# A change to a kernel

A Trainium2 kernel in raw Bass. Each change is traced through the code before it is run; then its result is given, and at the end why.

## The inputs

From the reference program:

~~~python
D_MODEL = 2048
BATCH = 1
SEQ = 256
DEPTH = 1
DEC_BATCH = 8
DEC_SEQ = 4
PAST_LEN = 2048
PAGE_SIZE = 128
SSM_EXPAND = 2
D_INNER = SSM_EXPAND * D_MODEL
HEAD_DIM = 64
SSM_HEADS = D_INNER // HEAD_DIM
N_GROUPS = 8
HEADS_PER_GROUP = SSM_HEADS // N_GROUPS
D_STATE = 128
CONV_WIDTH = 4
CONV_DIM = D_INNER + 2 * N_GROUPS * D_STATE
CHUNK = 128
S5_WIDTH = D_MODEL
S5_GROUP = 16
S5_GROUPS = S5_WIDTH // S5_GROUP
S5_STATE = 64
D_FF = ((8 * D_MODEL // 3 + 255) // 256) * 256
EPS = 1e-6
OFF_XBC = D_INNER
OFF_DT = OFF_XBC + CONV_DIM
OFF_U = OFF_DT + SSM_HEADS
OFF_GA = OFF_U + S5_WIDTH
OFF_GB = OFF_GA + D_MODEL
IN_DIM = OFF_GB + D_MODEL
kernel_name = 'hybrid_ssd_s5_gated_decoder_step'
~~~

The reference program's inputs, by name, type and shape:

~~~text
x_prompt: float32 [1, 256, 2048]
x_sample: float32 [8, 4, 2048]
state_ssm: float32 [1, 8, 64, 64, 128]
state_conv: float32 [1, 8, 3, 6144]
state_s5_re: float32 [1, 8, 128, 64]
state_s5_im: float32 [1, 8, 128, 64]
norm_mix_pre: float32 [1, 2048]
norm_mix_post: float32 [1, 2048]
norm_ffn_pre: float32 [1, 2048]
norm_ffn_post: float32 [1, 2048]
w_in: float32 [1, 2048, 16448]
conv_w: float32 [1, 4, 6144]
conv_b: float32 [1, 6144]
dt_bias: float32 [1, 64]
a_log: float32 [1, 64]
d_ssm: float32 [1, 64]
norm_ssm: float32 [1, 4096]
w_ssm_out: float32 [1, 4096, 2048]
s5_lambda_re: float32 [1, 128, 64]
s5_lambda_im: float32 [1, 128, 64]
s5_log_dt: float32 [1, 128]
s5_b_re: float32 [1, 128, 64, 16]
s5_b_im: float32 [1, 128, 64, 16]
s5_c_re: float32 [1, 128, 16, 64]
s5_c_im: float32 [1, 128, 16, 64]
s5_d: float32 [1, 2048]
w_glu: float32 [1, 2048, 4096]
w_out: float32 [1, 2048, 2048]
w_ffn_up: float32 [1, 2048, 11264]
w_ffn_down: float32 [1, 5632, 2048]
~~~

## The kernel

This version passes the check below. Parts that the changes do not touch are left out, as marked.

~~~python
from contextlib import ExitStack
import numpy as np
import concourse.bass as bass
from concourse import mybir
F32 = mybir.dt.float32
F32R = mybir.dt.float32r
ALU = mybir.AluOpType
ACT = mybir.ActivationFunctionType
ds = bass.ds
P = 128
D_MODEL = 2048
SEQ = 256
DB = 8
DL = 4
T = SEQ + DB * DL
TOK = [(0, 128), (128, 128), (256, 32)]
# ... lines 17 to 19 left out
NG = 8
HG = HEADS // NG
NS = 128
# ... lines 23 to 27 left out
D_FF = 5632
EPS = 1e-6
OFF_XBC = D_INNER
OFF_B = OFF_XBC + D_INNER
# ... lines 32 to 35 left out
KT = D_MODEL // P
# ... lines 37 to 39 left out
FT = D_FF // P
XR = 3 + SEQ + DB * (3 + DL)
XO = XR - 3
PAIRS = S5G // 2
NK = T // DL
PB = 8
# ... lines 46 to 55 left out
C_TAIL = C_IT1 + 28 * 7
C_GATE = C_TAIL + 20
C_GLU = C_GATE + 64
C_OUT = C_GLU + 64
C_UP = C_OUT + 32
# ... lines 61 to 80 left out
SHARED = {
# ... lines 82 to 86 left out
    'tbd_zero': ('dec_raw', 1), 'bbar_ready': ('a_exp', 1), 'u2_landed': ('x_landed', 48),
    'skip_landed': ('params_landed', 192), 's5_states_turned': ('x_rms', 2), 's5_states_ready': ('x_rstd', 2),
# ... lines 89 to 105 stand in the diff
NAMES = ['x_prompt', 'x_sample', 'state_ssm', 'state_conv', 'state_s5_re', 'state_s5_im',
         'norm_mix_pre', 'norm_mix_post', 'norm_ffn_pre', 'norm_ffn_post', 'w_in', 'conv_w', 'conv_b',
# ... lines 108 to 110 left out
OUTS = [('y_prompt', (1, SEQ, D_MODEL)), ('y_sample', (DB, DL, D_MODEL)),
# ... lines 112 to 123 left out
def build(nc, a, o):
    w_in = a['w_in'][0]
    w_ssm_out = a['w_ssm_out'][0]
    w_glu = a['w_glu'][0]
# ... lines 128 to 135 stand in the diff
    u_dram = nc.dram_tensor("u_scratch", (D_MODEL, DL * NK), F32, kind="Internal").ap()
    y5_dram = nc.dram_tensor("y5_scratch", (D_MODEL, DL * NK), F32, kind="Internal").ap()
    base = 16512
    top = nc.sbuf_usable_end
    used = {}
    def sb(name, shape, dt, at):
        n = 4
        for s in shape[1:]:
            n *= s
        end = (at + n + 31) // 32 * 32
        assert end <= top, (name, end, top)
        used[name] = (at, end)
        return nc.alloc_sbuf_tensor_at(name, list(shape), dt, offset=at), end
    at = base
    ident, at = sb("ident", [P, P], F32, at)
    ones, at = sb("ones", [P, P], F32, at)
    tri, at = sb("tri", [P, P], F32, at)
    btri, at = sb("btri", [32, 32], F32, at)
    bones, at = sb("bones", [32, 32], F32, at)
    bmask, at = sb("bmask", [96, DB], F32, at)
    eps1, at = sb("eps1", [P, 4], F32, at)
    sel, at = sb("sel", [P, 32], F32, at)
# ... lines 158 to 164 stand in the diff
    gcv, at = sb("gcv", [P, 5, 6], F32, at)
    gnv, at = sb("gnv", [P, 2, 4], F32, at)
    rstd, at = sb("rstd", [P, T], F32, at)
    sst, at = sb("sst", [P, T], F32, at)
    raw, at = sb("raw", [P, RING, 1024], F32, at)
    ring_raw_at = used["raw"][0]
    w_hi, at = sb("w_hi", [P, RING, 1024], F32R, at)
    w_lo, at = sb("w_lo", [P, RING, 1024], F32R, at)
    h_at = at
    h_hi, at = sb("h_hi", [P, KT, T], F32R, at)
    h_lo, at = sb("h_lo", [P, KT, T], F32R, at)
    free_at = at
    N_PRE, N_POST, N_FPRE, N_FPOST, V_CB, V_CW, V_NS, V_D5 = 0, 16, 32, 48, 64, 112, 304, 336
    ya, at = sb("ya", [P, KT, T], F32, at)
    ya_end = at
    y_hi, at = sb("y_hi", [P, 4, T], F32R, at)
    y_lo, at = sb("y_lo", [P, 4, T], F32R, at)
    craw, at = sb("craw", [P, 2, XR + 1], F32, at)
    cacc, at = sb("cacc", [P, 2, XO], F32, at)
    hist, at = sb("hist", [P, 6, 24], F32, at)
    cnew, at = sb("cnew", [P, 6, 27], F32, at)
    xc, at = sb("xc", [P, 2, 6, T], F32, at)
    zs, at = sb("zs", [P, 2, 4, T], F32, at)
    ssd_at = at
    xdt, at = sb("xdt", [P, 3, 512], F32, at)
    xw, at = sb("xw", [P, 4, 512], F32, at)
    btok, at = sb("btok", [P, 3, NS], F32, at)
    bm, at = sb("bm", [96, DB, NS], F32R, at)
    xws, _ = sb("xws", [96, 512], F32R, used["xw"][0] + 2 * 2048)
    bst, _ = sb("bst", [96, NS], F32R, used["btok"][0] + 2 * 4 * NS)
    cbm, at = sb("cbm", [P, T], F32, at)
    abc, at = sb("abc", [P, HG, T], F32, at)
    ee, at = sb("ee", [P, 4, 160], F32, at)
    ht, at = sb("ht", [P, 512], F32, at)
    offe, at = sb("offe", [P, 512], F32, at)
    yb, at = sb("yb", [P, 4, T], F32, at)
    h0, at = sb("h0", [P, 4, 4, NS], F32, at)
    h0t, at = sb("h0t", [P, 2, 512], F32, at)
    cst, _ = sb("cst", [24, 768], F32, used["h0t"][0])
    cout, at = sb("cout", [27, 768], F32, at)
    pout, at = sb("pout", [P, 512], F32, at)
    cth = craw[:, :, 3:3 + XO]
    th = craw[:, :, 3:3 + T]
    at = ssd_at
    xnat, at = sb("xnat", [P, 3, D_MODEL], F32, at)
    xts, at = sb("xts", [P, 3, T], F32, at)
    hf, at = sb("hf", [P, 3, T], F32, at)
    vraw, at = sb("vraw", [P, 4, P], F32, at)
    rowv, at = sb("rowv", [P, 3, HEADS], F32, at)
    dw, at = sb("dw", [P, 7, 3 * HEADS], F32, at)
    sx, at = sb("sx", [P, 4], F32, at)
    dtT, at = sb("dtT", [HEADS, T], F32, at)
    acsT, at = sb("acsT", [HEADS, T], F32, at)
    eacT, at = sb("eacT", [HEADS, T - P], F32, at)
    x_sq, _ = sb("x_sq", [P, D_MODEL], F32, h_at)
    at = used["ya"][0]
    qbd, at = sb("qbd", [P, 2, PB, P], F32, at)
    qbd2, at = sb("qbd2", [P, 2, PB, P], F32, at)
    pw5, at = sb("pw5", [P, 2, PB, P], F32, at)
    tm5, at = sb("tm5", [P, 2, 512], F32, at)
    en5, at = sb("en5", [P, 9, 2, PAIRS], F32, at)
    assert at <= used["xc"][0]
    x_at = used["xc"][0]
    u2, _ = sb("u2", [P, PAIRS, NK], F32, x_at)
    bbt, _ = sb("bbt", [P, 3, PAIRS, S5C], F32, x_at)
    uo, _ = sb("uo", [P, 2, T], F32, used["u2"][1] - 2 * T * 4)
    assert used["uo"][0] >= used["zs"][0] and used["uo"][1] <= used["zs"][0] + 4 * T * 4
    gs5, at = sb("gs5", [P, PAIRS, S5C], F32, used["u2"][1])
    sh5, at = sb("sh5", [P, 3, P], F32, at)
    bb5, at = sb("bb5", [P, 2, PAIRS, S5C], F32, at)
    assert used["bb5"][0] >= used["xdt"][0] and at <= used["xws"][0]
    ct5, at = sb("ct5", [P, 2, PAIRS, S5C], F32, at)
    pq5, at = sb("pq5", [P, 2, DL, PAIRS], F32, at)
    gth, at = sb("gth", [P, 2, T], F32, at)
    st5, at = sb("st5", [P, 72, 2, PAIRS], F32, top // 32 * 32 - 72 * 2 * PAIRS * 4)
    assert used["st5"][0] >= used["gth"][1] and used["gth"][1] >= used["abc"][0]
    cn5, at = sb("cn5", [P, 2, 8, P], F32, used["gth"][1])
    assert at <= used["abc"][1]
    sn5, at = sb("sn5", [PAIRS, 2, DB, P], F32, used["st5"][1] - 2 * DB * P * 4)
    assert used["sn5"][0] >= used["h0t"][0]
    pr5, at = sb("pr5", [P, 14, PAIRS], F32, used["craw"][0])
    ln5, at = sb("ln5", [PAIRS, 3, P], F32, at)
    ldt, at = sb("ldt", [PAIRS, 2], F32, at)
    assert used["ln5"][0] >= used["cacc"][0] and at <= used["cnew"][0]
    scr5, _ = sb("scr5", [P, 2, 2 * PAIRS], F32, used["cm"][0])
    rt5, _ = sb("rt5", [P, 2, P], F32, used["cm"][0])
    po5, at = sb("po5", [P, 2, DL, PAIRS], F32, used["tokv"][0])
    a4x, at = sb("a4x", [P, 2, PAIRS], F32, at)
    lam, at = sb("lam", [P, 3, PAIRS], F32, at)
    assert at <= used["tokv"][1]
    dd5, _ = sb("dd5", [P, PAIRS, S5C], F32, used["bb5"][0])
    tbd, _ = sb("tbd", [P, 2, PB, P], F32, used["pw5"][0])
    fin5, at = sb("fin5", [P, 2, 9, PAIRS], F32, used["ct5"][0])
    tmf, at = sb("tmf", [P, 9, PAIRS], F32, at)
    assert at <= used["ct5"][1]
    fo5, at = sb("fo5", [PAIRS, 18, P], F32, used["tbd"][0])
    assert at <= used["en5"][0]
    yt5, _ = sb("yt5", [P, KT, T], F32, used["u2"][0])
    gsq, at = sb("gsq", [P, 2, T], F32, used["bb5"][0])
    gar, at = sb("gar", [P, 2, T], F32, at)
    assert at <= used["bb5"][1]
    v_hi, at = sb("v_hi", [P, KT, T], F32R, used["st5"][0])
    v_lo, at = sb("v_lo", [P, KT, T], F32R, at)
    mixb, at = sb("mixb", [P, 4, 3, T], F32, used["ya"][0])
# ... lines 269 to 286 stand in the diff
        s0, s1, s2, s3 = side
        sems = {}
        def sem(name):
            name, _ = SHARED.get(name, (name, 0))
            if name not in sems:
                sems[name] = ctx.enter_context(nc.semaphore(name))
            return sems[name]
# ... lines 294 to 300 stand in the diff
        freed = sem("acc_freed")
        def reach(name, v):
            return sem(name), v + SHARED.get(name, (name, 0))[1]
        def wait(eng, name, v):
            if not isinstance(v, int) or v > 0:
                eng.wait_ge(*reach(name, v))
# ... lines 307 to 321 left out
        def _(sp):
            for c, (t0, n) in enumerate(TOK[:2]):
                sp.dma_start(xnat[:, c, :], a['x_prompt'][0, t0:t0 + n, :]).then_inc(sem("x_landed"), 16)
            sp.dma_start(xnat[0:32, 2, :], a['x_sample'].rearrange("b t d -> (b t) d")).then_inc(sem("x_landed"), 16)
            def load(c, q, slot, src, n=1024, two=False):
                if not isinstance(c, int) or c >= RING:
                    sp.wait_ge(lo_ready, c - (RING - 1))
                dst = raw[:, slot, 0:n]
                if two:
                    dst = dst.rearrange("p (t s n) -> p t s n", t=n // 256, s=2)
                    halves = [(dst[:, :, k, :], src[:, :, k, :]) for k in range(2)]
                else:
                    dst = dst.rearrange("p (t n) -> p t n", n=src.shape[-1])
                    halves = [(dst[:, 0:2], src[:, 0:2]), (dst[:, 2:], src[:, 2:])]
                for to, of in halves:
                    sp.dma_start(to, of).then_inc(landed[slot], 16)
            def rows(w, kc):
                return w[kc * 512:(kc + 1) * 512, :].rearrange("(t p) n -> p t n", p=P)
            def rows2(w, kc):
                return w[kc * 512:(kc + 1) * 512, :].rearrange("(t p) (s n) -> p t s n", p=P, s=2)
# ... lines 342 to 357 left out
                sp.wait_ge(sem("conv_rows_ready"), n + 1)
# ... lines 359 to 538 left out
            with sp.Fori(1, 4) as i:
                for b in range(4):
                    glu_chunks(i * 4 + b)
                    if b == 0:
                        sp.wait_ge(*reach("merged", i * 4 - 4))
                        mix_load(i * 4 - 1, 3)
                    else:
                        sp.wait_ge(*reach("merged", i * 4 + (b - 4)))
# ... lines 547 to 583 stand in the diff
            for m, v in ((ident, 0.0), (ones, 1.0), (tri, 1.0), (btri, 1.0), (bones, 1.0), (bmask, 1.0), (sh5, None)):
# ... lines 585 to 587 left out
            pool.affine_select(out=ident[:, :], in_=ident[:, :], compare_op=ALU.not_equal, fill=1.0,
# ... lines 589 to 636 left out
        def _(act):
            copy = lambda out, in_, **k: nc.scalar.activation(out, in_, ACT.Copy, **k)
# ... lines 639 to 646 left out
            for k, nm in enumerate(('dt_bias', 'a_log', 'd_ssm')):
                act.dma_start(rowv[:, k, :], a[nm].to_broadcast([P, HEADS])).then_inc(pl, 16)
            act.wait_ge(sem("x_landed"), 48)
            for c, (t0, n) in enumerate(TOK):
                wait(act, "x_squared", c)
                nc.scalar.activation(x_sq[0:n, :], xnat[0:n, c, :], ACT.Square, accum_out=sx[0:n, c:c + 1]).then_inc(sem("x_squared"), 1)
            act.wait_ge(sem("x_squared"), 3)
            act.wait_ge(sem("masks_made"), 26)
            nc.scalar.activation(sx[:, 0:2], sx[:, 0:2], ACT.Sqrt, scale=1.0 / D_MODEL, bias=eps1[:, 0:1]).then_inc(sem("x_rms"), 1)
            nc.scalar.activation(sx[0:32, 2:3], sx[0:32, 2:3], ACT.Sqrt, scale=1.0 / D_MODEL, bias=eps1[0:32, 0:1]).then_inc(sem("x_rms"), 1)
            act.wait_ge(sem("x_rstd_spread"), 1)
            copy(rstd[:, :], s3[:, 0:T]).then_inc(sem("rstd_copied"), 1)
# ... lines 659 to 669 stand in the diff
            act.wait_ge(sem("h_scaled"), KT)
            copy(h_hi[:, KT - 1, :], hf[:, (KT - 1) % 3, :]).then_inc(sem("h_rounded"), 1)
            def split(c, q, slot, n=1024):
                act.wait_ge(landed[slot], q * 32 + 32)
                if not isinstance(c, int) or c >= RING:
                    act.wait_ge(multiplied, c - (RING - 1))
                copy(w_hi[:, slot, 0:n], raw[:, slot, 0:n]).then_inc(hi_ready, 1)
            def split_at(g, t):
                split(chunk_at(g, t) + LEAD, quarter(g, t + LEAD), (t + LEAD) % 4)
            def conv_in(k, n, c_last, par):
                act.wait_ge(multiplied, c_last + 1)
# ... lines 681 to 685 left out
                src = acc_of(par, 8 + k // 2)[k % 2]
# ... lines 687 to 691 left out
                act.wait_ge(sem("conv_vectors"), n + 1)
                nc.scalar.activation(cacc[:, b, :], craw[:, b, 0:XO], ACT.Identity, bias=gcv[:, 0, k:k + 1],
                                     scale=gcv[:, 1, k:k + 1]).then_inc(sem("conv_tap0"), 1)
# ... lines 695 to 715 left out
                        act.wait_ge(sem("b_turned"), g + 1)
# ... lines 717 to 719 left out
                        copy(bst[32:64, :], s0[0:32, 256:384]).then_inc(sem("btok_ready"), 1)
                    if t == 5:
                        act.wait_ge(sem("xw_ready"), g * 4 + 4)
# ... lines 723 to 725 left out
                        act.wait_ge(sem("ht_ready"), g + 1)
# ... lines 727 to 739 left out
                        act.wait_ge(sem("y_gated"), g + 1)
# ... lines 741 to 743 left out
                            copy(y_hi[:, i, :], yb[:, i, :], scale=gnv[:, 0, i:i + 1]).then_inc(sem("y_rounded"), 1)
# ... lines 745 to 749 left out
                        act.wait_ge(sem("history_turned"), n + 1)
# ... lines 751 to 766 left out
                        copy(cout[:, 512:768], s3[0:27, 0:256]).then_inc(sem("conv_rows_ready"), 1)
# ... lines 768 to 782 left out
            act.wait_ge(sem("acs_turned"), 1)
            copy(acsT[:, :], s1[0:HEADS, 0:T]).then_inc(sem("acs_copied"), 1)
            nc.scalar.activation(eacT[:, :], s1[0:HEADS, P:T], ACT.Exp).then_inc(sem("acs_copied"), 1)
            act.wait_ge(sem("acs_copied"), 2)
# ... lines 787 to 817 left out
            def norm(k, scale, eps, summed=None):
                act.wait_ge(*reach(*(summed or ("squares_summed", min(k, 3)))))
                act.activation(rstd[:, :], s0[:, 0:T], ACT.Sqrt, scale=scale, bias=eps1[:, eps:eps + 1]).then_inc(sem("rms_ready"), 1)
            def splits(k, c0, t):
                act_c = k * 4 + (c0 + t + LEAD)
                split(act_c, k + (c0 + t + LEAD) // 4, (t + LEAD) % 4)
# ... lines 824 to 830 left out
                    act.wait_ge(sem("heads_ready"), NG)
# ... lines 832 to 917 left out
                    copy(v_hi[:, feature_tile(i), :], yt5[:, i, :]).then_inc(sem("v_rounded"), 1)
# ... lines 919 to 968 left out
            def glu(k, b):
# ... lines 970 to 973 left out
                nc.scalar.activation(gl[:, b, 0, :], acc[2 * ((129 + b) % 2) + 1][:, 0:T], ACT.Tanh, scale=0.25).then_inc(sem("glu_tanh"), 1)
                act.wait_ge(*reach("glu_summed", k + 1))
                copy(mg_hi[:, ds(k, 1), :].rearrange("p o t -> p (o t)"), gl[:, b, 1, :]).then_inc(sem("glu_rounded"), 1)
# ... lines 977 to 979 left out
            with act.Fori(1, 8) as i:
                glu(i * 2, 0)
                glu(i * 2 + 1, 1)
            def squared(k, b, c_last, s_sq, s_sum, sq, base_og):
                for m in range(2):
# ... lines 985 to 1017 stand in the diff
                up(i * 2, 0)
                up(i * 2 + 1, 1)
            def down(k, b, last=False):
                for t in range(12):
                    tt = t + LEAD
                    if last and tt >= 12:
# ... lines 1024 to 1029 stand in the diff
            with act.Fori(1, 3) as i:
                down(i * 2, 0)
# ... lines 1032 to 1042 stand in the diff
            def split(c, slot, n=1024):
                dve.wait_ge(hi_ready, c + 1)
                tt(w_lo[:, slot, 0:n], raw[:, slot, 0:n], w_hi[:, slot, 0:n].bitcast(F32), ALU.subtract).then_inc(lo_ready, 1)
# ... lines 1046 to 1065 left out
                    dve.wait_ge(sem("xT_copied"), i + 1)
                    wait(dve, "h_ready", i - 2)
                    stt(hf[:, i % 3, :], xts[:, i % 3, :], vec[:, N_PRE + i:N_PRE + i + 1], rstd[:, :],
                        ALU.mult, ALU.mult).then_inc(sem("h_scaled"), 1)
# ... lines 1070 to 1285 left out
            dve.tensor_copy(tokv[:, ACS:ACS + 2, :], s2[:, 0:128].rearrange("p (c h) -> p c h", c=2))
            link(dve.tensor_copy(tokv[0:32, ACS + 2, :], s2[0:32, 128:192]))
            tt(tokv[:, DEC:DEC + 2, :], s3[:, 0:128].rearrange("p (c h) -> p c h", c=2), tokv[:, ACS:ACS + 2, :], ALU.subtract)
            tt(tokv[0:32, DEC + 2, :], s3[0:32, 128:192], tokv[0:32, ACS + 2, :], ALU.subtract)
            dve.tensor_copy(tokv[:, CDEC, :], s3[:, 64:128]).then_inc(sem("dec_raw"), 1)
            for t in range(8, 28):
# ... lines 1292 to 1299 stand in the diff
                side_work(t, 0, 0, True, True)
# ... lines 1301 to 1314 left out
            t0, t1, t2 = [bbt[:, k] for k in range(3)]
# ... lines 1316 to 1387 left out
            def norm(k):
                dve.wait_ge(sem("rms_ready"), k)
                dve.reciprocal(rstd[:, :], rstd[:, :]).then_inc(sem("rstd_ready"), 1)
                dve.wait_ge(sem("rstd_ready"), k)
            def splits(k, c0, t):
                split(k * 4 + (c0 + t + LEAD), (t + LEAD) % 4)
            def tile(v, i):
                return v[:, ds(i, 1), :].rearrange("p o t -> p (o t)")
# ... lines 1396 to 1545 left out
            def glu(k, b, q):
# ... lines 1547 to 1555 left out
                dve.wait_ge(freed, k + 1)
                gb = mixb[:, b, 2, :].rearrange("p (k j) -> p k j", j=DL)
                stt(gb, gb, 1.0, v.rearrange("p (j k) -> p k j", j=DL), ALU.add, ALU.mult).then_inc(sem("glu_gated"), 1)
                dve.wait_ge(*reach("glu_gated", k + 1))
                dve.wait_ge(*reach("mix_normed", k + 1))
                stt(v, mixb[:, b, 2, :], 0.25, skip, ALU.mult, ALU.add).then_inc(sem("glu_summed"), 1)
                dve.wait_ge(*reach("glu_summed", k + 1))
                dve.wait_ge(*reach("glu_rounded", k + 1))
                tt(tile(mg_lo, k), v, tile(mg_hi, k).bitcast(F32), ALU.subtract).then_inc(sem("merged"), 1)
            with dve.Fori(0, 4) as i:
# ... lines 1566 to 1625 stand in the diff
                for t in range(12):
                    tt_ = t + LEAD
# ... lines 1628 to 1634 stand in the diff
            down(1, 1)
            with dve.Fori(1, 3) as i:
                down(i * 2, 0)
# ... lines 1638 to 1651 stand in the diff
            one = dict(start=True, stop=True)
            def turn(out, in_):
                k = in_.shape[0]
                return pe.transpose(out, in_, ident[0:k, 0:k])
            def chunk(c, slot, pair, xh, xl, tiles, first, last, width=2 * P, split=None, between=None):
                pe.wait_ge(lo_ready, c + 1)
                n = len(tiles)
                for i, kt in enumerate(tiles):
                    if split is not None:
                        pe.wait_ge(sem("y_split"), split + i)
                    for m in range(width // P):
                        o_ = acc[2 * pair + m][:, 0:T]
                        at_ = i * width + m * P
                        wh, wl = w_hi[:, slot, at_:at_ + P], w_lo[:, slot, at_:at_ + P]
                        mm(o_, wh, xh[:, kt, :], start=first and i == 0, stop=False)
                        mm(o_, wh, xl[:, kt, :], start=False, stop=False)
                        done = mm(o_, wl, xh[:, kt, :], start=False, stop=last and i == n - 1)
                    if between:
                        between(i)
                done.then_inc(multiplied, 1)
# ... lines 1672 to 1869 left out
            def sum_squares():
                mm(s0[:, 0:T], ones[:, :], sst[:, :], **one).then_inc(sem("squares_summed"), 1)
# ... lines 1872 to 1910 left out
            def outgroup(k, c0, pair, xh, xl, ready=None):
                for kc in range(4):
                    if ready:
                        pe.wait_ge(*reach(ready, 4 * kc + 4))
                    chunk(k * 4 + (c0 + kc), kc, pair, xh, xl, range(4 * kc, 4 * kc + 4), kc == 0, kc == 3)
# ... lines 1916 to 2017 left out
            for z in range(SLOTS):
# ... lines 2019 to 2028 left out
                if z < GATE0:
                    k = 5 + (z - U_LATE) // 4
                    pair = (15 + k) % 2
# ... lines 2032 to 2035 left out
                else:
                    k = (z - GATE0) // 4
                    pair = (113 + k) % 2
# ... lines 2039 to 2043 left out
            pe.wait_ge(*reach("v_ready", 16))
            def glu(k, b, ready=None):
# ... lines 2046 to 2048 left out
                outgroup(k, C_GLU, (129 + b) % 2, v_hi, v_lo, ready)
            glu(0, 0)
            glu(1, 1)
# ... lines 2052 to 2076 stand in the diff
                up(i * 2 + 1, 1)
            def down(k, b, ready=None):
                pe.wait_ge(freed, k + (24 + FT - 1))
                for i in range(12):
                    tiles = range(4 * i, 4 * i + 4) if i < 8 else range(32 + 3 * (i - 8), 35 + 3 * (i - 8))
# ... lines 2082 to 2105 stand in the diff
    from concourse.bass_utils import run_bass_kernel_spmd as _run
    nc = _bacc.Bacc("TRN2", target_bir_lowering=False, num_devices=1)
# ... lines 2108 to 2117 left out
~~~

## The check

Each version is built for the chip and then run in the instruction-level simulator with its race detector on. The run must end, and the outputs must be finite and agree with the reference within bounds. A version can fail by a data race, a semaphore race, a deadlock, NaN or inf, wrong values, a read of memory that it has not written, or a refusal by the build. The simulator fills memory that was never written with NaN and refuses most reads of bytes that still belong to an earlier tile.

## Change 1, to the kernel above

~~~diff
--- before.py
+++ after.py
@@ -89,17 +89,22 @@
     's5_finals_turned': ('x_squared', 3), 'fo_copied': ('dt_act', 3), 'glu_tanh': ('z_tanh', 32),
     'glu_gated': ('z_done', 32), 'gate_tanh': ('conv_tanh', 48), 'mix_gated': ('conv_out', 48),
     'f_tanh': ('conv_tap0', 48), 'f_silu': ('seg_clamped', 24), 'f_out': ('seg_exp', 24),
-    'f_rounded': ('m_ready', 24), 'f_split': ('xdt_ready', 24), 'glu_summed': ('b_turned', 8),
+    'f_rounded': ('m_ready', 24), 'f_split': ('y_gated', 8), 'glu_summed': ('b_turned', 8),
     'glu_rounded': ('cb_ready', 8), 'merged': ('x01_turned', 8), 'm_squared': ('x2_turned', 8),
-    'm_normed': ('y0_ready', 8), 'x1_ready': ('y1_ready', 8), 'v_rounded': ('h_rounded', 16),
-    'v_ready': ('h_ready', 16), 'h2_scaled': ('h_scaled', 16), 'h2_rounded': ('h_rounded', 32),
-    'h2_ready': ('h_ready', 32), 'x1_landed': ('xT_landed', 16), 'gelu_arg': ('ht_ready', 8),
+    'x1_ready': ('y1_ready', 8), 'v_rounded': ('h_rounded', 16),
+    'v_ready': ('h_ready', 16), 'h2_rounded': ('h_rounded', 32),
+    'h2_ready': ('h_ready', 32), 'gelu_arg': ('ht_ready', 8),
     'gelu_tanh': ('ht_copied', 8), 'gelu_out': ('off1_ready', 8),
     'ya_stored': ('prompt_state_stored', 128), 'gate_stored': ('conv_stored', 768), 'mix_normed': ('off1_scaled', 8),
     'mix_landed0': ('h0_landed0', 256), 'mix_landed1': ('h0_landed1', 256), 'mix_landed2': ('h0_landed2', 256),
     'mix_landed3': ('h0_landed3', 256),
     'skip_masked': ('cm_ready', 8), 'skip_added': ('read_copied', 8), 'finals_done': ('off2_ready', 8),
     't_shifted': ('bst_ready', 8), 'c_landed': ('acs_landed', 512), 'b_landed': ('decay_landed', 256),
+    'mt_ready': ('x_turned', 16), 'm_turned': ('xT_copied', 16), 'mT_copied': ('xw_ready', 32),
+    'sums_ready': ('x_rstd_spread', 1), 'rms_tokens': ('acs_turned', 1), 'rstd_tokens': ('acs_copied', 2),
+    'x1_turned': ('history_turned', 8), 'x1_squares': ('conv_vectors', 8), 'rstd2_sum': ('group_vectors', 8),
+    'rstd2_spread': ('heads_ready', 8 + 16), 'rstd2_ready': ('xdt_ready', 24), 'f_scaled': ('conv_rows_ready', 8),
+    'fw_ready': ('y_rounded', 32), 'f_turned': ('cb_masked', 8), 'fT_copied': ('btok_ready', 8),
     'r_product': ('conv_tapped', 144), 'r_copied': ('conv_in_ready', 48), 't_product': ('conv_rows', 48),
     't_copied': ('heads_ready', 8), 'ya_front': ('history_ready', 8), 'o_products': ('xws_rounded', 8), 'o_matrices': ('xws_ready', 8),
 }
@@ -128,8 +133,7 @@
     w_out = a['w_out'][0]
     w_up = a['w_ffn_up'][0]
     w_down = a['w_ffn_down'][0]
-    xT_dram = nc.dram_tensor("xT_scratch", (P, KT * T), F32, kind="Internal").ap()
-    x1_dram = nc.dram_tensor("x1_scratch", (P, KT * T), F32, kind="Internal").ap()
+    x1_dram = nc.dram_tensor("x1_scratch", (T, D_MODEL), F32, kind="Internal").ap()
     acs_dram = nc.dram_tensor("acs_scratch", (HEADS, T), F32, kind="Internal").ap()
     eac_dram = nc.dram_tensor("eac_scratch", (HEADS, T - P), F32, kind="Internal").ap()
     mix_dram = nc.dram_tensor("mix_scratch", (P, 3, KT, T), F32, kind="Internal").ap()
@@ -158,7 +162,7 @@
     cm, at = sb("cm", [P, DB, 32], F32, at)
     vec, at = sb("vec", [P, 64 + 48 + 192 + 48], F32, at)
     dcol, at = sb("dcol", [P, HEADS // 2], F32, at)
-    sx2, at = sb("sx2", [P, 2], F32, at)
+    sx2, at = sb("sx2", [P, 8], F32, at)
     tokv, at = sb("tokv", [P, 13, HEADS], F32, at)
     DT, DTA, ACS, DEC, CDEC = 0, 3, 6, 9, 12
     gtv, at = sb("gtv", [P, 13, HG], F32, at)
@@ -269,18 +273,24 @@
     gl, at = sb("gl", [P, 2, 2, T], F32, at)
     mg_hi, at = sb("mg_hi", [P, KT, T], F32R, used["v_hi"][0] - 2 * KT * T * 4)
     mg_lo, at = sb("mg_lo", [P, KT, T], F32R, at)
-    mt, at = sb("mt", [P, KT, T], F32, ya_end)
+    mT, at = sb("mT", [P, 3, D_MODEL], F32, used["ya"][0])
+    mt, at = sb("mt", [P, 2, 2, T], F32, at)
     msq, at = sb("msq", [P, 3, T], F32, at)
     assert at <= used["mg_hi"][0]
-    x1, _ = sb("x1", [P, KT, T], F32, used["ya"][0])
+    x1T, at = sb("x1T", [P, 3, D_MODEL], F32, used["v_hi"][0])
+    ss2, at = sb("ss2", [P, 3, 4], F32, at)
     f_hi, at = sb("f_hi", [P, FT, T], F32R, free_at)
     f_lo, at = sb("f_lo", [P, FT, T], F32R, at)
-    fg, at = sb("fg", [P, 2, 2, T], F32, at)
-    fsq, at = sb("fsq", [P, 2, T], F32, at)
-    fT, at = sb("fT", [P, KT, T], F32, h_at)
-    x1r, at = sb("x1r", [P, KT, T], F32, at)
+    fg, at = sb("fg", [P, 2, 3, T], F32, at)
+    fT, at = sb("fT", [P, 3, D_MODEL], F32, h_at)
+    xr0, at = sb("xr0", [P, D_MODEL], F32, at)
+    xr2b, at = sb("xr2b", [32, D_MODEL // 2], F32, at)
     assert at <= free_at
-    on, at = sb("on", [P, 3, D_MODEL], F32, free_at)
+    xr1, at = sb("xr1", [P, D_MODEL], F32, used["f_lo"][1])
+    xr2a, at = sb("xr2a", [32, D_MODEL // 2], F32, at)
+    fw, at = sb("fw", [P, 2, T], F32, at)
+    fsq, at = sb("fsq", [P, 2, T], F32, used["tokv"][0])
+    assert at <= used["tokv"][1]
     with ExitStack() as ctx:
         acc = [ctx.enter_context(nc.psum_tensor(f"acc{i}", [P, 512], F32)) for i in range(4)]
         side = [ctx.enter_context(nc.psum_tensor(f"side{i}", [P, 512], F32)) for i in range(4)]
@@ -294,7 +304,6 @@
         landed = [sem(f"chunk_landed{i}") for i in range(RING)]
         h0_landed = [sem(f"h0_landed{i}") for i in range(4)]
         h0_stored = [sem(f"h0_stored{i}") for i in range(4)]
-        xT_stored = [sem(f"xT_stored{i}") for i in range(3)]
         hi_ready = sem("w_hi_ready")
         lo_ready = sem("w_lo_ready")
         multiplied = sem("chunk_multiplied")
@@ -547,37 +556,51 @@
                         mix_load(i * 4 + (b - 1), b - 1)
             sp.wait_ge(*reach("merged", 12))
             mix_load(15, 3)
-            with sp.Fori(0, 8) as k:
+            def out_chunks(k):
                 for kc in range(4):
                     load(k * 4 + (C_OUT + kc), 0, kc, rows(w_out, kc)[:, :, ds(k * 256, 256)])
-            sp.wait_ge(*reach("merged", 16))
-            for k, s in enumerate(xT_stored):
-                sp.wait_ge(s, 16 * len(range(k, KT, 3)))
-            sp.dma_start(x1[:, :, :], xT_dram.rearrange("p (i t) -> p i t", i=KT)).then_inc(sem("xT_landed"), 16)
-            for c in range(4):
-                load(C_UP + c, 0, c, rows2(w_up, c)[:, :, :, 0:P], two=True)
-            sp.wait_ge(sem("x1_squared"), 16)
-            sp.dma_start(x1_dram.rearrange("p (i t) -> p i t", i=KT), x1[:, :, :]).then_inc(sem("x1_stored"), 16)
-            with sp.Fori(1, FT) as k:
+            for k in range(3):
+                out_chunks(k)
+            sp.wait_ge(multiplied, C_OUT)
+            for c, (t0, n) in enumerate(TOK[:2]):
+                sp.dma_start(x1T[:, c, :], a['x_prompt'][0, t0:t0 + n, :]).then_inc(sem("xT_landed"), 16)
+            sp.dma_start(x1T[0:32, 2, :], a['x_sample'].rearrange("b t d -> (b t) d")).then_inc(sem("xT_landed"), 16)
+            with sp.Fori(3, 8) as k:
+                out_chunks(k)
+            def up_chunks(k):
                 for kc in range(4):
                     load(k * 4 + (C_UP + kc), 0, kc, rows2(w_up, kc)[:, :, :, ds(k * P, P)], two=True)
+            up_chunks(0)
+            up_chunks(1)
+            sp.wait_ge(*reach("x1_ready", 12))
+            for c, (t0, n) in enumerate(TOK):
+                sp.dma_start(x1_dram[t0:t0 + n, :], x1T[0:n, c, :]).then_inc(sem("x1_stored"), 16)
+            with sp.Fori(2, FT) as k:
+                up_chunks(k)
             def down(k, i):
                 r0, n = (i * 4, 4) if i < 8 else (32 + (i - 8) * 3, 3)
                 src = w_down[r0 * P:(r0 + n) * P, :].rearrange("(t p) n -> p t n", p=P)[:, :, ds(k * 256, 256)]
                 load(k * 12 + (C_DOWN + i), 0, i % 4, src, n=n * 256)
             for i in range(12):
                 down(0, i)
-            sp.wait_ge(sem("x1_stored"), 16)
+            sp.wait_ge(sem("x1_stored"), 48)
             sp.wait_ge(multiplied, C_DOWN)
-            sp.dma_start(x1r[:, :, :], x1_dram.rearrange("p (i t) -> p i t", i=KT)).then_inc(sem("x1_landed"), 16)
+            sp.wait_ge(*reach("f_split", FT))
+            sp.dma_start(xr0[:, :], x1_dram[0:P, :]).then_inc(sem("x1_landed"), 16)
+            sp.dma_start(xr1[:, :], x1_dram[P:2 * P, :]).then_inc(sem("x1_landed"), 16)
+            sp.dma_start(xr2a[:, :], x1_dram[2 * P:T, 0:D_MODEL // 2]).then_inc(sem("x1_landed"), 16)
+            sp.dma_start(xr2b[:, :], x1_dram[2 * P:T, D_MODEL // 2:]).then_inc(sem("x1_landed"), 16)
             with sp.Fori(1, 8) as k:
                 for i in range(12):
                     down(k, i)
-            sp.wait_ge(sem("out_rows"), 12)
-            for c, (t0, n) in enumerate(TOK[:2]):
-                sp.dma_start(o['y_prompt'][0, t0:t0 + n, :], on[:, c, :]).then_inc(sem("y_stored"), 16)
-            sp.dma_start(o['y_sample'].rearrange("b t d -> (b t) d"), on[0:32, 2, :]).then_inc(sem("y_stored"), 16)
-            sp.wait_ge(sem("y_stored"), 48)
+            y_s = o['y_sample'].rearrange("b t d -> (b t) d")
+            for j in range(4):
+                cols = slice(j * 512, (j + 1) * 512)
+                for c, (t0, n) in enumerate(TOK):
+                    sp.wait_ge(sem("y_ready"), 3 * j + c + 1)
+                    dst = o['y_prompt'][0, t0:t0 + n, cols] if c < 2 else y_s[:, cols]
+                    sp.dma_start(dst, fT[0:n, c, cols]).then_inc(sem("y_stored"), 16)
+            sp.wait_ge(sem("y_stored"), 16 * 12)
         @block.gpsimd
         def _(pool):
             made = sem("masks_made")
@@ -659,11 +682,8 @@
             for i in range(KT):
                 act.wait_ge(sem("x_turned"), i + 1)
                 if i >= 3:
-                    act.wait_ge(xT_stored[i % 3], 16 * (i // 3))
                     act.wait_ge(sem("h_scaled"), i - 2)
                 copy(xts[:, i % 3, :], acc[i % 4][:, 0:T]).then_inc(sem("xT_copied"), 1)
-                act.wait_ge(sem("xT_copied"), i + 1)
-                act.dma_start(xT_dram[:, i * T:(i + 1) * T], xts[:, i % 3, :]).then_inc(xT_stored[i % 3], 16)
                 if i:
                     act.wait_ge(sem("h_scaled"), i)
                     copy(h_hi[:, i - 1, :], hf[:, (i - 1) % 3, :]).then_inc(sem("h_rounded"), 1)
@@ -985,33 +1005,53 @@
                     act.wait_ge(multiplied, c_last + 1)
                     wait(act, s_sum, k * 2 + (m - 1))
                     nc.scalar.activation(sq[:, m, :], acc[2 * ((base_og + b) % 2) + m][:, 0:T], ACT.Square).then_inc(sem(s_sq), 1)
+            def rows_copy(k, b, s_turned, s_copied, dst):
+                act.wait_ge(*reach(s_turned, k + 1))
+                cols = ds(k * 256, 256)
+                copy(dst[:, 0:2, cols], side[2 * b][:, :].rearrange("p (c n) -> p c n", c=2))
+                copy(dst[0:32, 2, cols], side[2 * b + 1][0:32, 0:256]).then_inc(sem(s_copied), 1)
+            def rms_tokens(n):
+                act.wait_ge(*reach("sums_ready", n))
+                act.activation(sx2[:, 2:4], s1[:, 256:258], ACT.Sqrt, scale=1.0 / D_MODEL, bias=eps1[:, 1:2])
+                act.activation(sx2[0:32, 4:5], s1[0:32, 258:259], ACT.Sqrt, scale=1.0 / D_MODEL,
+                               bias=eps1[0:32, 1:2]).then_inc(sem("rms_tokens"), 1)
             def proj(k, b):
                 for t in range(4):
                     splits(k, C_OUT, t)
+                    if t == 3 and not (isinstance(k, int) and k == 0):
+                        rows_copy(k - 1, 1 - b, "m_turned", "mT_copied", mT)
                 squared(k, b, k * 4 + (C_OUT + 3), "m_squared", "m_summed", msq, 145)
             proj(0, 0)
             proj(1, 1)
             with act.Fori(1, 4) as i:
                 proj(i * 2, 0)
                 proj(i * 2 + 1, 1)
-            norm(2, 1.0 / D_MODEL, 1)
-            for i in range(KT):
-                act.wait_ge(*reach("x1_ready", i + 1))
-                wait(act, "x1_summed", i - 1)
-                nc.scalar.activation(msq[:, i % 2, :], x1[:, i, :], ACT.Square).then_inc(sem("x1_squared"), 1)
-            norm(3, 1.0 / D_MODEL, 0, summed=("x1_summed", KT))
-            for i in range(KT):
-                act.wait_ge(*reach("h2_scaled", i + 1))
-                copy(h_hi[:, i, :], msq[:, i % 3, :]).then_inc(sem("h2_rounded"), 1)
+            rms_tokens(1)
+            rows_copy(7, 1, "m_turned", "mT_copied", mT)
+            splits(0, C_UP, 0)
+            for j in range(4):
+                for i in range(4 * j, 4 * j + 4):
+                    act.wait_ge(*reach("x1_turned", i + 1))
+                    copy(h_hi[:, i, :], side[i % 4][:, 0:T], scale=vec[:, N_FPRE + i:N_FPRE + i + 1]).then_inc(sem("h2_rounded"), 1)
+                for c, (t0, n) in enumerate(TOK):
+                    wait(act, "x1_squares", 3 * j + c)
+                    nc.scalar.activation(msq[0:n, 0:2, :].rearrange("p k t -> p (k t)")[:, 0:512], x1T[0:n, c, j * 512:(j + 1) * 512],
+                                         ACT.Square, accum_out=ss2[0:n, c, j:j + 1]).then_inc(sem("x1_squares"), 1)
+            act.wait_ge(*reach("rstd2_sum", 2))
+            act.activation(sx2[:, 5:8], ss2[:, :, 0:1].rearrange("p c o -> p (c o)"), ACT.Sqrt, scale=1.0 / D_MODEL,
+                           bias=eps1[:, 0:1]).then_inc(sem("rms_tokens"), 1)
             def up(k, b, last=False):
-                for t in range(4):
+                first = isinstance(k, int) and k == 0
+                for t in range(1 if first else 0, 4):
+                    if first and t == 3:
+                        act.wait_ge(*reach("rstd2_spread", 1))
+                        copy(rstd[:, :], s3[:, 0:T]).then_inc(sem("rstd2_ready"), 1)
                     splits(k, C_UP, t)
-                act.wait_ge(multiplied, k * 4 + (C_UP + 4))
+                act.wait_ge(*reach("f_scaled", k + 1))
                 wait(act, "f_split", k - 1)
-                nc.scalar.activation(fg[:, b, 0, :], acc[2 * ((153 + b) % 2)][:, 0:T], ACT.Tanh, scale=0.5).then_inc(sem("f_tanh"), 1)
+                nc.scalar.activation(fg[:, b, 0, :], fg[:, b, 1, :], ACT.Tanh, scale=0.5).then_inc(sem("f_tanh"), 1)
                 act.wait_ge(*reach("f_out", k + 1))
-                copy(f_hi[:, ds(k, 1), :].rearrange("p o t -> p (o t)"), fg[:, b, 1, :]).then_inc(sem("f_rounded"), 1)
-            act.wait_ge(sem("x1_stored"), 16)
+                copy(f_hi[:, ds(k, 1), :].rearrange("p o t -> p (o t)"), fg[:, b, 2, :]).then_inc(sem("f_rounded"), 1)
             up(0, 0)
             up(1, 1)
             with act.Fori(1, FT // 2) as i:
@@ -1024,6 +1064,8 @@
                         continue
                     n = 1024 if tt % 12 < 8 else 768
                     split(k * 12 + (C_DOWN + tt), k * 3 + (C_DOWN + tt) // 4, tt % 4, n)
+                    if t == 5 and not (isinstance(k, int) and k == 0):
+                        rows_copy(k - 1, 1 - b, "f_turned", "fT_copied", fT)
                 squared(k, b, k * 12 + (C_DOWN + 11), "f_squared", "f_summed", fsq, 197)
             down(0, 0)
             down(1, 1)
@@ -1032,11 +1074,8 @@
                 down(i * 2 + 1, 1)
             down(6, 0)
             down(7, 1, last=True)
-            norm(4, 1.0 / D_MODEL, 1)
-            for c, (t0, n) in enumerate(TOK):
-                for j in range(4):
-                    act.wait_ge(sem("out_turned"), 4 * c + j + 1)
-                    copy(on[0:n, c, j * 512:(j + 1) * 512], side[j][0:n, :]).then_inc(sem("out_rows"), 1)
+            rms_tokens(2)
+            rows_copy(7, 1, "f_turned", "fT_copied", fT)
         @block.vector
         def _(dve):
             tt, stt, ts = dve.tensor_tensor, dve.scalar_tensor_tensor, dve.tensor_scalar
@@ -1292,8 +1331,6 @@
                 split_at(-1, t)
                 side_work(t, -1, 1, False, True)
             dve.wait_ge(sem("dec_ready"), 1)
-            for k, s in enumerate(xT_stored):
-                dve.wait_ge(s, 16 * len(range(k, KT, 3)))
             for t in range(28):
                 if t >= 8:
                     split_at(0, t)
@@ -1566,60 +1603,86 @@
                 for b in range(4):
                     glu(i * 4 + b, b, i)
             dve.memset(sst[:, :], 0.0).then_inc(sem("sst_zero"), 1)
-            def summed(k, b, s_sq, s_sum, sq, dst, base_og):
+            def summed(k, b, s_sq, s_sum, sq, dst, s_dst, w, base_og):
                 for m in range(2):
                     dve.wait_ge(*reach(s_sq, k * 2 + (m + 1)))
-                    dve.tensor_copy(tile(dst, k * 2 + m), acc[2 * ((base_og + b) % 2) + m][:, 0:T]).then_inc(sem(s_sum + "_copied"), 1)
+                    ts(dst[:, m, :], acc[2 * ((base_og + b) % 2) + m][:, 0:T], vec[:, ds(k * 2 + (w + m), 1)], None,
+                       ALU.mult).then_inc(sem(s_dst), 1)
                     wait(dve, s_sum, k * 2 + m)
                     tt(sst[:, :], sst[:, :], sq[:, m, :], ALU.add).then_inc(sem(s_sum), 1)
-                dve.wait_ge(sem(s_sum + "_copied"), k * 2 + 2)
+                dve.wait_ge(*reach(s_dst, k * 2 + 2))
                 dve.wait_ge(*reach(s_sum, k * 2 + 2))
                 dve.tensor_copy(sx2[:, 0:1], eps1[:, 0:1]).then_inc(freed, 1)
+            def rstd_tokens(n):
+                dve.wait_ge(*reach("rms_tokens", n))
+                v, m = (sx2[:, 2:4], sx2[0:32, 4:5])
+                dve.reciprocal(v, v).then_inc(sem("rstd_tokens"), 1)
+                dve.reciprocal(m, m).then_inc(sem("rstd_tokens"), 1)
             def proj(k, b):
                 for t in range(4):
                     splits(k, C_OUT, t)
-                summed(k, b, "m_squared", "m_summed", msq, mt, 145)
-            dve.wait_ge(sem("sst_zero"), 1)
+                wait(dve, "m_turned", k - 1)
+                summed(k, b, "m_squared", "m_summed", msq, mt[:, b], "mt_ready", N_POST, 145)
+            dve.memset(ss2[:, :, :], 0.0).then_inc(sem("sst_zero"), 1)
+            dve.wait_ge(sem("sst_zero"), 2)
             proj(0, 0)
             proj(1, 1)
             with dve.Fori(1, 4) as i:
                 proj(i * 2, 0)
                 proj(i * 2 + 1, 1)
-            norm(2)
-            dve.memset(sst[:, :], 0.0).then_inc(sem("sst_zero"), 1)
-            dve.wait_ge(sem("xT_landed"), 16)
-            dve.wait_ge(sem("sst_zero"), 2)
-            for i in range(KT + 1):
-                if i < KT:
-                    stt(mt[:, i, :], mt[:, i, :], vec[:, N_POST + i:N_POST + i + 1], rstd[:, :], ALU.mult, ALU.mult).then_inc(sem("m_normed"), 1)
-                if 1 <= i <= KT:
-                    dve.wait_ge(*reach("m_normed", i))
-                    tt(x1[:, i - 1, :], x1[:, i - 1, :], mt[:, i - 1, :], ALU.add).then_inc(sem("x1_ready"), 1)
-            norm(3)
-            for i in range(KT + 1):
-                if i < KT:
-                    wait(dve, "h2_ready", i - 2)
-                    stt(msq[:, i % 3, :], x1[:, i, :], vec[:, N_FPRE + i:N_FPRE + i + 1], rstd[:, :],
-                        ALU.mult, ALU.mult).then_inc(sem("h2_scaled"), 1)
-                if i >= 1:
-                    dve.wait_ge(*reach("h2_scaled", i))
-                    dve.wait_ge(*reach("h2_rounded", i))
-                    tt(h_lo[:, i - 1, :], msq[:, (i - 1) % 3, :], h_hi[:, i - 1, :].bitcast(F32), ALU.subtract).then_inc(sem("h2_ready"), 1)
+            splits(0, C_UP, 0)
+            rstd_tokens(1)
+            dve.wait_ge(*reach("rstd_tokens", 2))
+            dve.wait_ge(sem("xT_landed"), 48)
+            def x1_block(j):
+                wait(dve, "mT_copied", 2 * j + 2)
+                for c, (t0, n) in enumerate(TOK):
+                    v = x1T[0:n, c, j * 512:(j + 1) * 512]
+                    stt(v, mT[0:n, c, j * 512:(j + 1) * 512], sx2[0:n, 2 + c:3 + c], v, ALU.mult, ALU.add).then_inc(sem("x1_ready"), 1)
+            def h2_remainder(j):
+                for i in range(4 * j, 4 * j + 4):
+                    dve.wait_ge(*reach("h2_rounded", i + 1))
+                    stt(h_lo[:, i, :], side[i % 4][:, 0:T], vec[:, N_FPRE + i:N_FPRE + i + 1], h_hi[:, i, :].bitcast(F32),
+                        ALU.mult, ALU.subtract).then_inc(sem("h2_ready"), 1)
+            x1_block(0)
+            x1_block(1)
+            h2_remainder(0)
+            x1_block(2)
+            h2_remainder(1)
+            x1_block(3)
+            h2_remainder(2)
+            h2_remainder(3)
+            dve.wait_ge(*reach("x1_squares", 12))
+            tt(ss2[:, :, 0:2], ss2[:, :, 0:2], ss2[:, :, 2:4], ALU.add).then_inc(sem("rstd2_sum"), 1)
+            dve.wait_ge(*reach("rstd2_sum", 1))
+            tt(ss2[:, :, 0:1], ss2[:, :, 0:1], ss2[:, :, 1:2], ALU.add).then_inc(sem("rstd2_sum"), 1)
+            dve.wait_ge(*reach("rms_tokens", 2))
+            dve.reciprocal(sx2[:, 5:8], sx2[:, 5:8]).then_inc(sem("rstd_tokens"), 1)
             def up(k, b):
-                for t in range(4):
+                for t in range(1 if isinstance(k, int) and k == 0 else 0, 4):
                     splits(k, C_UP, t)
                 pair = (153 + b) % 2
-                v = fg[:, b, 1, :]
+                a_, b_, v = fg[:, b, 1, :], fg[:, b, 2, :], fg[:, b, 2, :]
+                if isinstance(k, int) and k == 0:
+                    dve.wait_ge(*reach("rstd2_ready", 1))
+                dve.wait_ge(multiplied, k * 4 + (C_UP + 4))
+                wait(dve, "f_split", k - 1)
+                tt(a_, acc[2 * pair][:, 0:T], rstd[:, :], ALU.mult).then_inc(sem("f_scaled"), 1)
+                tt(b_, acc[2 * pair + 1][:, 0:T], rstd[:, :], ALU.mult).then_inc(freed, 1)
                 dve.wait_ge(*reach("f_tanh", k + 1))
-                stt(v, fg[:, b, 0, :], 1.0, acc[2 * pair][:, 0:T], ALU.add, ALU.mult).then_inc(sem("f_silu"), 1)
+                stt(a_, fg[:, b, 0, :], 1.0, a_, ALU.add, ALU.mult).then_inc(sem("f_silu"), 1)
                 dve.wait_ge(*reach("f_silu", k + 1))
-                tt(v, v, acc[2 * pair + 1][:, 0:T], ALU.mult).then_inc(sem("f_out"), 1)
+                tt(v, a_, b_, ALU.mult).then_inc(sem("f_out"), 1)
                 dve.wait_ge(*reach("f_out", k + 1))
-                dve.tensor_copy(sx2[:, 1:2], eps1[:, 0:1]).then_inc(freed, 1)
                 dve.wait_ge(*reach("f_rounded", k + 1))
                 tt(tile(f_lo, k), v, tile(f_hi, k).bitcast(F32), ALU.subtract).then_inc(sem("f_split"), 1)
-            dve.wait_ge(sem("x1_stored"), 16)
-            with dve.Fori(0, FT // 2) as i:
+            up(0, 0)
+            up(1, 1)
+            with dve.Fori(1, 10) as i:
+                up(i * 2, 0)
+                up(i * 2 + 1, 1)
+            dve.wait_ge(sem("x1_stored"), 48)
+            with dve.Fori(10, FT // 2) as i:
                 up(i * 2, 0)
                 up(i * 2 + 1, 1)
             def down(k, b, last=False):
@@ -1628,7 +1691,8 @@
                     if last and tt_ >= 12:
                         continue
                     split(k * 12 + (C_DOWN + tt_), tt_ % 4, 1024 if tt_ % 12 < 8 else 768)
-                summed(k, b, "f_squared", "f_summed", fsq, fT, 197)
+                wait(dve, "f_turned", k)
+                summed(k, b, "f_squared", "f_summed", fsq, fw, "fw_ready", N_FPOST, 197)
             dve.memset(sst[:, :], 0.0).then_inc(sem("sst_zero"), 1)
             dve.wait_ge(sem("sst_zero"), 3)
             down(0, 0)
@@ -1638,14 +1702,16 @@
                 down(i * 2 + 1, 1)
             down(6, 0)
             down(7, 1, last=True)
-            norm(4)
-            dve.wait_ge(*reach("x1_landed", 16))
-            for i in range(KT + 1):
-                if i < KT:
-                    stt(fT[:, i, :], fT[:, i, :], vec[:, N_FPOST + i:N_FPOST + i + 1], rstd[:, :], ALU.mult, ALU.mult).then_inc(sem("f_normed"), 1)
-                if i >= 1:
-                    dve.wait_ge(sem("f_normed"), i)
-                    tt(x1r[:, i - 1, :], x1r[:, i - 1, :], fT[:, i - 1, :], ALU.add).then_inc(sem("y_ready"), 1)
+            rstd_tokens(2)
+            dve.wait_ge(*reach("rstd_tokens", 5))
+            dve.wait_ge(sem("x1_landed"), 64)
+            for j in range(4):
+                dve.wait_ge(*reach("fT_copied", 2 * j + 2))
+                cols = slice(j * 512, (j + 1) * 512)
+                for c, (t0, n) in enumerate(TOK):
+                    x = (xr0[:, cols], xr1[:, cols], (xr2a, xr2b)[j // 2][:, (j % 2) * 512:(j % 2 + 1) * 512])[c]
+                    v = fT[0:n, c, cols]
+                    stt(v, v, sx2[0:n, 2 + c:3 + c], x, ALU.mult, ALU.add).then_inc(sem("y_ready"), 1)
         @block.tensor
         def _(pe):
             mm = pe.matmul
@@ -2052,25 +2118,62 @@
             with pe.Fori(1, 8) as i:
                 glu(i * 2, 0)
                 glu(i * 2 + 1, 1)
-            def proj(k, b, ready=None):
+            def rows_turn(src, b):
+                for m in range(2):
+                    for c, (t0, n) in enumerate(TOK):
+                        bank = side[2 * b][0:n, c * 256 + m * P:c * 256 + (m + 1) * P] if c < 2 else side[2 * b + 1][0:n, m * P:(m + 1) * P]
+                        last = turn(bank, src[:, m, t0:t0 + n])
+                return last
+            def m_turn(k, b):
+                pe.wait_ge(*reach("mt_ready", k * 2 + 2))
+                wait(pe, "mT_copied", k - 1)
+                rows_turn(mt[:, b], b).then_inc(sem("m_turned"), 1)
+            def f_turn(k, b):
+                pe.wait_ge(*reach("fw_ready", k * 2 + 2))
+                wait(pe, "fT_copied", k - 1)
+                rows_turn(fw, b).then_inc(sem("f_turned"), 1)
+            def token_sums():
+                for c, (t0, n) in enumerate(TOK):
+                    last = mm(s1[0:n, 256 + c:257 + c], sst[:, t0:t0 + n], ones[:, 0:1], **one)
+                last.then_inc(sem("sums_ready"), 1)
+            def proj(k, b):
                 pe.wait_ge(freed, k + 15)
-                outgroup(k, C_OUT, (145 + b) % 2, mg_hi, mg_lo, ready)
-            proj(0, 0, "merged")
+                for kc in range(4):
+                    if isinstance(k, int) and k == 0:
+                        pe.wait_ge(*reach("merged", 4 * kc + 4))
+                    chunk(k * 4 + (C_OUT + kc), kc, (145 + b) % 2, mg_hi, mg_lo, range(4 * kc, 4 * kc + 4), kc == 0, kc == 3)
+                    if kc == 1 and not (isinstance(k, int) and k == 0):
+                        m_turn(k - 1, 1 - b)
+            proj(0, 0)
             proj(1, 1)
             with pe.Fori(1, 4) as i:
                 proj(i * 2, 0)
                 proj(i * 2 + 1, 1)
+            pe.wait_ge(*reach("mT_copied", 7))
             pe.wait_ge(*reach("m_summed", 16))
-            sum_squares()
-            pe.wait_ge(sem("rms_ready"), 2)
+            token_sums()
+            m_turn(7, 1)
             for i in range(KT):
-                pe.wait_ge(sem("x1_squared"), i + 1)
-                last = mm(s0[:, 0:T], ones[:, :], msq[:, i % 2, :], start=i == 0, stop=i == KT - 1)
-                last.then_inc(sem("x1_summed"), 1)
-            def up(k, b, ready=None):
+                pe.wait_ge(*reach("x1_ready", 3 * (i // 4 + 1)))
+                if i == 0:
+                    pe.wait_ge(*reach("rms_tokens", 1))
+                if i == 2:
+                    pe.wait_ge(*reach("mT_copied", 8))
+                wait(pe, "h2_ready", i - 3)
+                for c, (t0, n) in enumerate(TOK):
+                    last = turn(side[i % 4][:, t0:t0 + n], x1T[0:n, c, i * P:(i + 1) * P])
+                last.then_inc(sem("x1_turned"), 1)
+            def up(k, b):
                 pe.wait_ge(freed, k + 23)
-                outgroup(k, C_UP, (153 + b) % 2, h_hi, h_lo, ready)
-            up(0, 0, "h2_ready")
+                outgroup(k, C_UP, (153 + b) % 2, h_hi, h_lo, "h2_ready" if isinstance(k, int) and k == 0 else None)
+            def rstd_spread():
+                pe.wait_ge(*reach("rstd_tokens", 3))
+                pe.wait_ge(*reach("h2_ready", 16))
+                for c, (t0, n) in enumerate(TOK):
+                    last = mm(s3[:, t0:t0 + n], sx2[0:n, 5 + c:6 + c].to_broadcast([n, P]), ident[0:n, 0:n], **one)
+                last.then_inc(sem("rstd2_spread"), 1)
+            up(0, 0)
+            rstd_spread()
             up(1, 1)
             with pe.Fori(1, FT // 2) as i:
                 up(i * 2, 0)
@@ -2082,24 +2185,17 @@
                     if ready:
                         pe.wait_ge(*reach(ready, tiles[-1] + 1))
                     chunk(k * 12 + (C_DOWN + i), i % 4, (197 + b) % 2, f_hi, f_lo, tiles, i == 0, i == 11)
+                    if i == 3 and not (isinstance(k, int) and k == 0):
+                        f_turn(k - 1, 1 - b)
             down(0, 0, "f_split")
             down(1, 1)
             with pe.Fori(1, 4) as i:
                 down(i * 2, 0)
                 down(i * 2 + 1, 1)
+            pe.wait_ge(*reach("fT_copied", 7))
             pe.wait_ge(*reach("f_summed", 16))
-            pe.wait_ge(sem("rms_ready"), 3)
-            sum_squares()
-            pe.wait_ge(sem("rstd_ready"), 4)
-            for c, (t0, n) in enumerate(TOK):
-                for j in range(4):
-                    if c:
-                        pe.wait_ge(sem("out_rows"), 4 * (c - 1) + j + 1)
-                    else:
-                        pe.wait_ge(sem("y_ready"), 4 * j + 4)
-                    for i in range(4):
-                        last = turn(side[j][0:n, i * P:(i + 1) * P], x1r[:, 4 * j + i, t0:t0 + n])
-                    last.then_inc(sem("out_turned"), 1)
+            token_sums()
+            f_turn(7, 1)
 def kernel(**inputs):
     import numpy as _np
     import concourse.bacc as _bacc
~~~

### Trace

1. Hunks in order.
 - SHARED: renamed or new aliases (`f_split`, `mt_ready`, `rstd2_spread`, `fw_ready` and others) put on used-up semaphores.
 - DRAM: `xT_dram` goes; `x1_dram` becomes (T, D_MODEL).
 - SBUF: `sx2` [P,8]; `mT`, `mt`, `msq` from `ya`; `x1T`, `ss2` at `v_hi`; `fg` [P,2,3,T] after `f_lo`; `fT`, `xr0`, `xr2b` over `h_at`; `xr1`, `xr2a`, `fw` from the end of `f_lo`; `fsq` over `tokv`.
 - Semaphores: the `xT_stored` list goes.
 - SP: input reload to `x1T`, three `x1_stored` stores, the `xr*` loads, twelve output stores.
 - ACT: `rows_copy`, `rms_tokens`, `h_hi` straight from PSUM, squares into `ss2`, a new `up`.
 - DVE: `summed` scales into `mt`/`fw`; `x1_block`, `h2_remainder`; `up` reads both acc banks; the `x1_stored` wait moves behind `Fori(1, 10)`.
 - PE: `rows_turn`, `token_sums`, x1 transposes, `rstd_spread`, `f_turn`.

2. Space in bytes, T = 288, HEADS = 64. From 16512: masks to `sel` end at 18496; `cm` 19520; `vec` 20928; `dcol` 21056; `sx2` 21088 (32 bytes before and after); `tokv` 24416; `gtv` 24832; `gcv` 24960; `gnv` 24992; `rstd` 26144; `sst` 27296. RING is left out, but slots run 0..3, so 4: `raw`, `w_hi`, `w_lo` end at 76448. `h_hi` 94880, `h_lo` 113312 = `free_at`.

3. Is there room for the tail? `f_hi` 113312..164000, `f_lo` ..214688, `xr1` ..222880, `xr2a` ..226976, `fw` ..229280. The old allocation chain gives `ya` 131744, `y_lo` 140960, `craw` 143488, `cacc` 145984, `cnew` 147232, `xc` 161056, `zs` 170272, `abc` 200608, `yb` 211872, `h0` 220064, `h0t` 224160, `cout` 227232, `pout` 229280. The passing kernel already reaches 229280, so `fw` fits. `fT` + `xr0` + `xr2b` = 24576 + 8192 + 4096 = 36864, exactly the two h tiles. `fsq` takes 2304 of `tokv`'s 3328.

4. Where is `x1T`? The Trainium skill's SBUF page puts the active partition at 224 KiB = 229376 bytes, so `top` lies between 229280 and 229376. `st5` starts at `top // 32 * 32 - 36864`, so `v_hi` and `x1T` start between 192416 and 192512. With 192512, `x1T` is 192512..217088 and its chunk c = 2 is 208896..217088; `ss2` is 217088..217136.

5. Proj buffers: `mT` is 113312..137888, `mt` ..142496, `msq` ..145952, below `mg_hi` at 155648. `mixb` and `gl` lie in `mT`; the first `rows_copy` waits `m_turned` 1, which follows `mt_ready` 2, after DVE's last glu. That is closed.

6. PSUM in the mix stage. `m_turn(k-1, 1-b)` waits `mt_ready` 2k and `mT_copied` k-2; for k = 1 it fills side 0 and 1, for k = 2 side 2 and 3. `mt[:, b]` is rewritten at k only after `m_turned` k-1, so its former user k-2 is turned. `token_sums` uses columns 256..258 of s1 after `mT_copied` 7, when side 0/1 have been read. x1 transposes i = 0,1 sit behind `rms_tokens` 1, i = 2 behind `mT_copied` 8, i = 4 behind `h2_ready` 1. Each bank has one reader at a time: DVE waits `h2_rounded`.

7. Deadlock through x1? DVE issues blocks 0 and 1, then remainder 0; PE needs `x1_ready` 3 for i = 0..3 and 6 for i = 4..7; ACT's squares for j = 0 need nothing later. Block 3 precedes remainder 2, and remainder 2 needs `x1_ready` 9 only. `rstd_spread` needs `rstd_tokens` 3: two from the first call plus the reciprocal. ACT reaches the `rstd2_spread` wait at t = 3 after earlier splits. No cycle shows, though LEAD is left out.

8. Reload of `x1T`: `sp.wait_ge(multiplied, C_OUT)` means all glu chunks over `v_hi`/`v_lo` are done. The `ss2` memset comes after DVE's last `merged`, which needed those same sums. `ss2` is zero beyond the 32 rows of c = 2, so its square root is finite.

9. Now the moved wait. The old code held both ACT and DVE on `x1_stored` before any `up`. ACT's wait is deleted, and DVE's stands after `up(0)`, `up(1)` and i = 1..9, that is k = 0..19. For `f_lo`, tile k = 19 ends at 164000 + 20·1152 = 187040, below `x1T`; the first tile to touch it is k = 24. That part is safe, and `f_hi` ends at 164000.

10. Does anything else in `up` touch `x1T`? `fg` starts at 214688 and has 6912 bytes, to 221600. `fg[:, 0, 0, :]` is 214688..215840, `fg[:, 0, 1, :]` ..216992, `fg[:, 0, 2, :]` ..218144. `x1T` chunk 2 runs to 217088. The overlap is 2400 bytes: columns 1448..2047 of `x1T[0:32, 2, :]`, on partitions 0..31. With `top` at 229280 the overlap is still 2304 bytes.

11. Who reads these columns late? SP issues `sp.dma_start(x1_dram[t0:t0 + n, :], x1T[0:n, c, :])` for c = 2 after `x1_ready` 12. Who writes? DVE in `up(0)`: `tt(a_, acc[2 * pair][:, 0:T], rstd[:, :], ALU.mult)` into `fg[:, 0, 1, :]`, then `b_`; ACT's Tanh writes `fg[:, 0, 0, :]`.

12. Could another wait order them? DVE's waits before `a_` are `rstd2_ready` 1, `multiplied` C_UP + 4, and the split waits. The chunks split by then are at most C_UP + 3 + LEAD. With four slots LEAD is at most 4, giving C_UP + 7, the last chunk of `up_chunks(1)`, issued before the stores. The skill's DMA page says completion is not FIFO per issuing engine and only the full semaphore count tells that a DMA is done. `x1_stored` is waited on by DVE at k = 20 and by SP later, never by ACT. No edge leads from the c = 2 store to the `fg` writes of k = 0.

13. PE and ACT readers of the same bytes are ordered: PE's transposes by `h2_ready` 16 before `rstd_spread`, the ACT squares by `x1_squares` 12, and the `ss2` reads by `rms_tokens` 2. The only loose reader is the DMA.

14. The rest, briefly. `xr1` overwrites `fg` after `f_split` 44, which is closed. `fw` is single, with `wait(dve, "f_turned", k)` before rewriting and `f_turn(k-1)` at chunk 3 of down k. Output stores wait `y_ready` 3j + c + 1, issued in that order by DVE. `x1_landed` reaches 64 from four loads.

15. Weighing: space, PSUM and the counts close. The `x1T` chunk 2 store against the `fg` writes of the first `up` has no ordering on any schedule, and it is met there. A wrong `y_sample` could follow when the timing is unlucky, but the unordered pair comes first. The forecast is a data race.

Verdict before the run: it fails with a data race (chance of passing: 7 in 100).

### Result

The version failed with a data race.

~~~text
RaceCondition: Single-core race (core 0)
WRITE(fg_155) without proper synchronization with prior op READ(x1T_151) that updates x1_stored to 48, but this WRITE only waited on x1_stored >= 0. The prior op is SDMA packets on HWDGE queue of SP (qSPDynamicHW) engines 0,1,2,3,4,5,6,7,8,9,10,11,12,13,14,15 (#1226 on engine 0).
Prior Instruction I-2385 :  SP DMACopy out=[dt.float32@x1_scratch_set+524288:[[2048, 32], [1, 2048]]] in=[dt.float32@x1T_151_set+4096:[[6144, 32], [1, 2048]]] queue=qSPDynamicHW mode=Copy oob_is_err=True cce_op=AluOpType.bypass single_packet=False ant_dge_precooked=True  update:S[x1_stored]+=16
Current Instruction I-9668 : DVE TensorTensor wait:S[chunk_multiplied]>=424 out=[dt.float32@fg_155_set+288:[[1728, 128], [1, 288]]] in=[dt.float32@acc2_set:[[512, 128], [1, 288]], dt.float32@rstd_65_set:[[288, 128], [1, 288]]] op=AluOpType.mult  update:S[conv_rows_ready]++1
~~~

## Why change 1 failed

Another version passed the same check. Against the failing version:

~~~diff
--- before.py
+++ after.py
@@ -279,9 +279,10 @@
     assert at <= used["mg_hi"][0]
     x1T, at = sb("x1T", [P, 3, D_MODEL], F32, used["v_hi"][0])
     ss2, at = sb("ss2", [P, 3, 4], F32, at)
+    fg, at = sb("fg", [P, 2, 3, T], F32, at)
     f_hi, at = sb("f_hi", [P, FT, T], F32R, free_at)
     f_lo, at = sb("f_lo", [P, FT, T], F32R, at)
-    fg, at = sb("fg", [P, 2, 3, T], F32, at)
+    assert at <= used["ss2"][0]
     fT, at = sb("fT", [P, 3, D_MODEL], F32, h_at)
     xr0, at = sb("xr0", [P, D_MODEL], F32, at)
     xr2b, at = sb("xr2b", [32, D_MODEL // 2], F32, at)
@@ -1702,7 +1703,7 @@
                 down(i * 2 + 1, 1)
             down(6, 0)
             down(7, 1, last=True)
-            rstd_tokens(2)
+            rstd_tokens(3)
             dve.wait_ge(*reach("rstd_tokens", 5))
             dve.wait_ge(sem("x1_landed"), 64)
             for j in range(4):
~~~

The message pairs SP's third `x1_stored` store, which reads `x1T[0:32, 2, :]` (offset 4096), with DVE's `tt(a_, acc[2 * pair][:, 0:T], rstd[:, :], ALU.mult)` at `up(0, 0)`, writing `fg[:, 0, 1, :]` (offset 288). `fg` follows `f_lo` at 214688, so `a_` covers 215840..216992. `x1T` chunk 2 ends at about 217088, so the bytes are shared on partitions 0..31. DVE waits `multiplied` 424 there, and `x1_stored` 48 only before `Fori(10, FT // 2)`; ACT's `x1_stored` wait is gone.

In the passing kernel `fg` had the same start, but `x1` lay at `ya`, and both engines waited `x1_stored` before any `up`.

The repair allocates `fg` after `ss2`, at about 217152..224064, with `assert at <= used["ss2"][0]` for `f_lo`. This removes the overlap, a cure.

The Trainium skill's DMA page says that only the full semaphore count shows that a DMA has finished, so a chip could store overwritten residuals for `y_sample`; how likely is not run.

The other hunk cures a second fault. `rstd_tokens(2)` at the end waits `rms_tokens` 2, already reached by the single `rstd2` square root; the final root is increment 3. The reciprocal could run on stale values. This was masked by the earlier stop and not run alone.

The trace in hindsight. The forecast was right. Steps 10 to 12 decided it, with the same store and the same `a_` write that the message names; its 424 is C_UP + 4. Step 15 is false where it says "the counts close": `rms_tokens` is incremented three times, and the last `rstd_tokens(2)` waits for two, which the trace missed; the passing version has `rstd_tokens(3)`. RING and HEADS in step 2 and the LEAD bound in step 12 rest on left-out lines. The result settles the doubt whether `multiplied` orders the store.

To carry over. When a change moves a DMA's source buffer and postpones or deletes the wait on its completion, compare byte ranges for every buffer written before the remaining wait, scratch tiles included, not only the large one the wait was placed for. When a new step increments a shared count between two numbered calls, renumber the later call.
